# A change to a kernel

A Trainium2 kernel in Tile. Each change is traced through the code before it is run; then its result is given, and at the end why.

## The inputs

From the reference program:

~~~python
D_MODEL = 1024
BATCH = 1
SEQ = 512
DEPTH = 2
GRID_W = 64
CTX_LEN = 256
N_EVEN = (DEPTH + 1) // 2
N_ODD = DEPTH // 2
S5_WIDTH = D_MODEL // 2
S5_H = 16
S5_GROUPS = S5_WIDTH // S5_H
S5_P = 64
CONV_WIDTH = D_MODEL - S5_WIDTH
CONV_K = 31
IN_EVEN = S5_WIDTH + 2 * CONV_WIDTH
POOL_WINDOWS = (2, 4, 8, 16)
POOL_GROUPS = len(POOL_WINDOWS)
POOL_CH = D_MODEL // POOL_GROUPS
D_FF = 4 * D_MODEL
N_MOD = 6
EPS = 1e-6
DT_MIN = 1e-3
DT_MAX = 1e-1
LAMBDA_RE_MAX = -1e-4
kernel_name = 'hybrid_s5_conformer_pool_dit'
~~~

The reference program's inputs, by name, type and shape:

~~~text
x: float32 [1, 512, 1024]
c: float32 [1, 1024]
ctx: float32 [1, 256, 1024]
c_ctx: float32 [1024]
w_ada: float32 [2, 1024, 6144]
b_ada: float32 [2, 6144]
norm_mix_g: float32 [2, 1024]
norm_mlp_g: float32 [2, 1024]
w_in: float32 [1, 1024, 1536]
w_out: float32 [1, 1024, 1024]
s5_lam_re: float32 [1, 2, 32, 64]
s5_lam_im: float32 [1, 2, 32, 64]
s5_log_step: float32 [1, 2, 32]
s5_b_re: float32 [1, 2, 32, 64, 16]
s5_b_im: float32 [1, 2, 32, 64, 16]
s5_c_re: float32 [1, 2, 32, 16, 64]
s5_c_im: float32 [1, 2, 32, 16, 64]
s5_d: float32 [1, 512]
s5_w_glu: float32 [1, 512, 512]
conv_w: float32 [1, 31, 512]
conv_b: float32 [1, 512]
conv_ln_g: float32 [1, 512]
conv_ln_b: float32 [1, 512]
pool_w: float32 [1, 4, 256, 256]
pool_b: float32 [1, 4, 256]
pool_scale: float32 [1, 1024]
mlp_w1: float32 [2, 1024, 4096]
mlp_w2: float32 [2, 4096, 1024]
final_g: float32 [1024]
~~~

## The kernel

This version passes the check below. Parts that the changes do not touch are left out, as marked.

~~~python
import math
import numpy as np
import concourse.bass as bass
import concourse.tile as tile
from concourse import mybir
F32 = mybir.dt.float32
F32R = mybir.dt.float32r
I32 = mybir.dt.int32
AF = mybir.ActivationFunctionType
OP = mybir.AluOpType
PSUM = bass.MemoryType.PSUM
DRAM = bass.MemoryType.DRAM
D = 1024
L = 512
LC = 256
KT = 8
NG = 32
PH = 16
T = 8
NCH = L // T
NCC = LC // T
NJ = NCH + NCC
FF = 4096
EPS = 1e-6
CONVK = 31
WINS = (2, 4, 8, 16)
NLEV = 10
GQ = 4
NST = NG // GQ
VP = L + 31
X4 = L + 28
SLOT = 544
RING0 = (3, 2, 2)
RING1 = (4, 3, 3)
NTMP = 6
PACE = "000000001201010013323223210322001332222132021330"
ENG = dict(
# ... lines 38 to 46 left out
GLT = "mnsc"
WT = "cc"
YB = 1
AT = "c"
GWT = (("g", "g", "g", "g"), ("cv", "cv", "cv", "GT"))
REV = (1,)
CWH = ("h", "h", "h", "wraw")
WSEQ = ("1A", "0A", "0B", "1B")
NT = "m"
ZS = 1
UT = "smsmsmsm"
GTG = "mm"
KTG = "mn"
KQ = "P"
XQ = "P"
OQ = "P"
FOG = 2
FILL0 = ("v0 a3", "", "")
FILL = ("v1", "", "c0 v2 a2", "c1 c2 v3", "a3 y", "c3", "h k a4 n", "w7 z", "g w9 w9")
NREST = (1, 1, 1, 1, 2, 2, 2, 2)
NB = 16
LB = 5
CORD = ((), (), (), (0, 1), (2, 3, 4), (), (), (5, 6, 7))
SLOTS = dict(e=7, g=4, cv=3)
HALF = (slice(0, L // 2), slice(L // 2, L))
POOLSRC = (slice(0, 264), slice(264, L))
# ... lines 73 to 78 left out
GELU_C = 2.0 * math.sqrt(2.0 / math.pi)
SM = {}
# ... lines 81 to 85 left out
SMW = _o
def body(tc, I, out, dbg=None):
    nc = tc.nc
    V, S, G, PE = nc.vector, nc.scalar, nc.gpsimd, nc.tensor
    dma = nc.sync.dma_start
    def dq(t, i):
        return S.dma_start if t[i % len(t)] == "S" else dma
    def tt(e, o, a, b, op):
        e.tensor_tensor(o, a, b, op=op)
    def mul(e, o, a, b):
        e.tensor_tensor(o, a, b, op=OP.mult)
    def add(e, o, a, b):
        e.tensor_tensor(o, a, b, op=OP.add)
    def sub(e, o, a, b):
        e.tensor_tensor(o, a, b, op=OP.subtract)
    def ts(o, a, s1, op0, s2=None, op1=None):
        if s2 is None:
            V.tensor_scalar(o, a, s1, None, op0=op0)
        else:
            V.tensor_scalar(o, a, s1, s2, op0=op0, op1=op1)
    def stt(o, a, s, b, op0, op1):
        V.scalar_tensor_tensor(o, a, s, b, op0=op0, op1=op1)
    def f(ap):
        return ap.bitcast(F32)
    def E(what, i):
        t = ENG[what]
        return {"V": V, "G": G, "S": S}[t[i % len(t)]]
    def EC(what, i=0):
        return [E(what, 6 * i + k) for k in range(6)]
    def copy(e, o, a):
        if e is S:
            S.activation(o, a, AF.Copy)
        else:
            e.tensor_copy(o, a)
    def split(o_h, o_l, src, eh, el):
        copy(eh, o_h, src)
        sub(el, o_l, src, f(o_h))
    def mm3(ps, wh, wl, xh, xl, first, last):
        PE.matmul(ps, wh, xh, start=first, stop=False)
        PE.matmul(ps, wh, xl, start=False, stop=False)
        PE.matmul(ps, wl, xh, start=False, stop=last)
    with tc.tile_pool(name="persist", bufs=1) as P, tc.tile_pool(name="ps", bufs=1, space=PSUM) as PS:
        nh = P.tile([128, KT, L], F32R, name="nh")
        nl = P.tile([128, KT, L], F32R, name="nl")
        sm = P.tile([128, SMW], F32, name="sm")
        ident = P.tile([128, 128], F32, name="ident")
        ones = P.tile([128, 128], F32, name="ones")
        mod = P.tile([128, 2, 6, KT], F32, name="mod")
        def smv(n):
            o, w = SM[n]
            return sm[:, o:o + w]
# ... lines 137 to 139 left out
        def rsqrt_small(ps_ap, m, n, scale):
            x = P.tile([128, 4], F32, name="rs_x", tag="rs_x", bufs=2)[:m, :n]
            yi = P.tile([128, 4], I32, name="rs_y", tag="rs_y", bufs=2)[:m, :n]
            t = P.tile([128, 4], F32, name="rs_t", tag="rs_t", bufs=2)[:m, :n]
            y = f(yi)
            ts(x, ps_ap, scale, OP.mult, EPS, OP.add)
            ts(yi, x.bitcast(I32), -0.5, OP.mult, 1597463007.0, OP.add)
            for _ in range(3):
                mul(V, t, y, y)
                stt(t, x, -0.5, t, OP.mult, OP.mult)
                stt(y, t, 1.5, y, OP.add, OP.mult)
            return y
        def blocks(ntok):
            nj = -(-ntok // 128)
            while ntok % nj:
                nj += 1
            return nj, ntok // nj
        def bcast_rsqrt(sums, ntok, dim, tag="m"):
            nj, m = blocks(ntok)
            ps = bank("ps_ms", tag)
            for j in range(nj):
                for i, sq in enumerate(sums):
                    PE.matmul(ps[:m, j:j + 1], sq[:, j * m:(j + 1) * m], ones[:, 0:1], start=i == 0,
                              stop=i == len(sums) - 1)
            y = rsqrt_small(ps[:m, :nj], m, nj, 1.0 / dim)
            dg = tmp("dg")[:m, 0:ntok]
            mul(V, dg.rearrange("p (a b) -> p a b", a=nj), ident[:m, None, :m].to_broadcast([m, nj, m]),
                y[:, :, None].to_broadcast([m, nj, m]))
            pr = bank("ps_r", tag)
            PE.matmul(pr[:, :ntok], ones[:m], dg, start=True, stop=True)
            return pr[:, :ntok]
        def bank(nm, tag):
            return PS.tile([128, 512], F32, name=nm, tag=tag, bufs=dict(s=4, c=2, m=1, n=1)[tag])
        def tmp(nm, n=512, dt=F32):
            return P.tile([128, 512], dt, name=nm, tag="t", bufs=NTMP)[:, :n]
        def htile(nm, shape):
            return P.tile(shape, F32, name=nm, tag="H", bufs=1)
        dma(sm, I["sm"])
        G.memset(ones, 1.0)
        G.memset(ident, 0.0)
        G.affine_select(out=ident, in_=ident, compare_op=OP.not_equal, fill=1.0, base=0,
                        pattern=[[-1, 128]], channel_multiplier=1)
        class Ring:
            def __init__(self, pool, bufs):
                self.pool, self.bufs = pool, bufs
            def raw(self, src, shape):
                w = self.pool.tile([128] + list(shape), F32, name="wraw", tag="wraw", bufs=self.bufs[0])
                dma(w, src)
                return w
            def get(self, src, shape, eh=S, el=V):
                w = self.raw(src, shape)
                wh = self.pool.tile([128] + list(shape), F32R, name="whi", tag="whi", bufs=self.bufs[1])
                wl = self.pool.tile([128] + list(shape), F32R, name="wlo", tag="wlo", bufs=self.bufs[2])
                copy(eh, wh, w)
                a, b, c = (x if len(shape) == 2 else x.rearrange("p a b c d -> p (a b) c d") for x in (wl, w, wh))
                n = a.shape[1]
                for i in range(0, n, n // (2 if el is G else 1)):
                    sl = slice(i, i + n // (2 if el is G else 1))
                    sub(el, a[:, sl], b[:, sl], f(c[:, sl]))
                return wh, wl
        posr = smv("posr").rearrange("p (d r) -> p d r", d=4)
        posc = smv("posc").rearrange("p (d r) -> p d r", d=4)
        def load_x(t):
            for d0 in range(0, KT, 2):
                dma(t[:, d0:d0 + 2], I["xT"][:, d0:d0 + 2])
        def add_pos(e, t, d):
            hv = t[:, d].rearrange("p (r c) -> p r c", r=8)
            pe = posr[:, d, :, None] if d < 4 else posc[:, d - 4, None, :]
            add(e, hv, hv, pe.to_broadcast([128, 8, 64]))
        def sumsq(h, tk):
            n = tk.stop - tk.start
            acc = {}
            for d in range(KT):
                q = tmp("sq", n)
                S.activation(q, h[:, d, tk], AF.Square)
                c = E("sq", d)
                if c in acc:
                    add(E("sq", d), acc[c], acc[c], q)
                else:
                    acc[c] = q
            return list(acc.values())
        def norm_mod(h, tk, a, b, e):
            n = tk.stop - tk.start
            R = bcast_rsqrt(sumsq(h, tk), n, D)
            if "G" in ENG[e]:
                rb = tmp("rb", n)
                copy(S, rb, R)
            for d in range(KT):
                t = tmp("tn", n)
                x = E(e, d)
                mul(x, t, h[:, d, tk], rb if x is G else R)
                yield d, t, a(d), b(d)
        def mlp_norm(h, l, tk):
            for d, t, a, b in norm_mod(h, tk, lambda d: mod[:, l, 4, d:d + 1], lambda d: mod[:, l, 3, d:d + 1], "tn"):
                S.activation(t, t, AF.Identity, bias=b, scale=a)
                split(nh[:, d, tk], nl[:, d, tk], t, E("nc", d), E("nl", d))
        def out_proj(ring, h, d, parts, tk, tags="sc"):
            n = tk.stop - tk.start
            ps = bank("ps_o", tags[d % 2])[:, :n]
            for part in parts:
                wh, wl = ring.get(I["wout"][d, part], [4, 128], el=E("wo", 2 * d + part))
                for kt in range(4):
                    x = 4 * part + kt
                    mm3(ps, wh[:, kt], wl[:, kt], nh[:, x, tk], nl[:, x, tk],
                        part == parts[0] and kt == 0, part == parts[-1] and kt == 3)
            stt(h[:, d, tk], ps, mod[:, 0, 2, d:d + 1], h[:, d, tk], OP.mult, OP.add)
        def mixer0(P0):
            ring = Ring(P0, RING0)
            PG = P0.tile([128, 2, NG, T], F32, name="PG")
            PO = P0.tile([128, 2, NG, T], F32, name="PO")
            ph = P0.tile([128, 2, NLEV, NG], F32, name="ph")
            R8 = P0.tile([128, NG], F32, name="R8")
            EB = P0.tile([128, 2, NG, NB], F32, name="EB")
            Bb = P0.tile([128, 2, NG, PH], F32, name="Bb")
            Cc = P0.tile([128, 2, NG, PH], F32, name="Cc")
            dsk = P0.tile([PH, NG], F32, name="dsk")
            S2 = P0.tile([128, KT, 32], F32, name="S2")
            sel = P0.tile([128, 32], F32, name="sel")
            def w4(nm, tag, dt=F32, n=512):
                w = SLOT if tag == "cv" else 512
                return P0.tile([128, w], dt, name=nm, tag=tag, bufs=SLOTS[tag])[:, :n]
            lre = P0.tile([128, NG], F32, name="lre")
            lim = P0.tile([128, NG], F32, name="lim")
            lst = P0.tile([128, NG], F32, name="lst")
            dma(lst, I["lst"])
            dma(lre, I["lam"][:, 0])
            x0 = htile("x0", [128, KT, L])
            load_x(x0)
            ctx = P0.tile([128, KT, LC], F32, name="ctx", tag="A")
            G.memset(S2, 0.0)
            cs = P0.tile([128, 2, KT], F32, name="cs")
            cT = smv("c").rearrange("p (v k) -> p v k", v=2)
            S.activation(cs, cT, AF.Sigmoid)
            mul(V, S2[:, :, 0:2].rearrange("p k v -> p v k"), cT, cs)
            V.tensor_reduce(sel, ident.rearrange("p (j r) -> p r j", j=4), axis=mybir.AxisListType.X, op=OP.add)
            def ada_half(src):
                r = []
                for i in range(2):
                    w = w4("wah", "g")
                    dma(w.rearrange("p (k m) -> p k m", m=128), src[:, 4 * i:4 * i + 4])
                    r += [w[:, k * 128:k * 128 + 128] for k in range(4)]
                return r
            def ada_full(src):
                w = ring.raw(src, [KT, 128])
                return [w[:, k] for k in range(KT)]
            def ada_pe(srcs, ld, tag="n"):
                n = len(srcs)
                ws = [l(src) for l, src in zip(ld, srcs)]
                def go():
                    ps = bank("ps_ada", tag)
                    for i, w in enumerate(ws):
                        for kt in (0, 2, 4, 6, 1, 3, 5, 7):
                            j = kt // 2
                            PE.matmul(ps[32 * j:32 * j + 32, i * 128:i * 128 + 128], S2[:, kt, :], w[kt],
                                      start=kt % 2 == 0, stop=kt % 2 == 1, tile_position=(0, 32 * j))
                    a = P0.tile([128, 256], F32, name="ada", tag="ada", bufs=1)[:, :n * 128]
                    copy(S, a, ps[:, 0:n * 128])
                    p2 = ps[:, 256:256 + 2 * n]
                    for i in range(n):
                        PE.matmul(p2[:, 2 * i:2 * i + 2], a[:, i * 128:i * 128 + 128], sel[:, 0:2], start=True, stop=True)
                    return p2.rearrange("p (m v) -> p m v", v=2)
                return go
            scr = P0.tile([128, NG * 128], F32, name="scr", tag="U")
            used = [0]
            def small(n=NG, dt=F32):
                r = scr[:, used[0]:used[0] + n]
                used[0] += n
                return r.bitcast(dt) if dt is not F32 else r
            sx = P0.tile([128, 2, L], F32, name="sx", tag="ysb")
            Rs = [small(L), small(LC)]
            def norm_x():
                for d in range(KT):
                    add_pos(E("pos", d), x0, d)
                    if d < 2:
                        S.activation(sx[:, d], x0[:, d], AF.Square)
                    else:
                        q = w4("sq", "cv")
                        S.activation(q, x0[:, d], AF.Square)
                        add(V, sx[:, d % 2], sx[:, d % 2], q)
                add(V, sx[:, 0], sx[:, 0], sx[:, 1])
                copy(S, Rs[0], bcast_rsqrt([sx[:, 0]], L, D))
            def norm_c():
                qs = []
                for d in range(0, KT, 2):
                    q = w4("sq", "cv")
                    S.activation(q.rearrange("p (a b) -> p a b", a=2), ctx[:, d:d + 2], AF.Square)
                    if qs:
                        add(G, qs[0], qs[0], q)
                    qs.append(q)
                add(G, qs[0][:, 0:LC], qs[0][:, 0:LC], qs[0][:, LC:2 * LC])
                copy(S, Rs[1], bcast_rsqrt([qs[0][:, 0:LC]], LC, D))
            Br_, Bi_ = (P0.tile([128, NG * PH], F32, name="Bx", tag="K2", bufs=2) for _ in range(2))
            ux = [bank("ux", "s") for _ in range(4)]
            uc = [bank("uc", "c") for _ in range(2)]
            ab = P0.tile([128, KT, 2, 2], F32, name="ab")
            adas, wus = {}, {}
            def u_load(d):
# ... lines 337 to 345 left out
                if d == 3:
                    dma(Cc, I["C"])
                    dma(dsk, I["dsk"])
            def u_ada(d):
                p2 = adas[d]()
                bd = bada[:, 0].rearrange("p (m d) -> p m d", d=KT)[:, 0:2, d, None].to_broadcast([128, 2, 2])
                add(V, ab[:, d], p2, bd)
                ts(ab[:, d, 1], ab[:, d, 1], 1.0, OP.add, gv[:, 0, d:d + 1], OP.mult)
            whl = {}
            def u_mod(src, R, n, d, v, oh, ol, el):
                t = tmp("tn", n)
                mul(V, t, src, R)
                t2 = tmp("tm", n)
                S.activation(t2.rearrange("p (k c) -> p k c", k=T), t.rearrange("p (c k) -> p k c", k=T),
                             AF.Identity, bias=ab[:, d, 0, v:v + 1], scale=ab[:, d, 1, v:v + 1])
                split(oh, ol, t2, V, el)
            def u_mm(xh, xl, d, dst):
                wh, wl = whl[d]
                for i, ps in enumerate(dst):
                    ks = slice(128 * i, 128 * i + 128)
                    PE.matmul(ps, xh[:, ks], wh, start=d == 0, stop=False)
                    PE.matmul(ps, xh[:, ks], wl, start=False, stop=False)
                    PE.matmul(ps, xl[:, ks], wh, start=False, stop=d == KT - 1)
            def w_step(d):
                whl[d] = w4("wuh", "e", F32R), w4("wul", "e", F32R)
                split(*whl[d], wus[d], S, V)
            def x_step(d):
                u_mod(x0[:, d], Rs[0], L, d, 0, nh[:, d], nl[:, d], E("ul", d))
                u_mm(nh[:, d], nl[:, d], d, ux)
            def c_step(d):
                c2 = w4("c2", "cv", F32R)
                ch, cl = c2[:, 0:LC], c2[:, LC:2 * LC]
                u_mod(ctx[:, d], Rs[1], LC, d, 1, ch, cl, E("ucl", d))
                u_mm(ch, cl, d, uc)
            def expm(x, n, e_out, em_out):
                ki, kf, fr, p = small(n, I32), small(n), small(n), small(n)
                ts(x, x, -87.0, OP.max, 88.0, OP.min)
                ts(ki, x, LOG2E, OP.mult)
                V.tensor_copy(kf, ki)
                stt(fr, kf, -LN2H, x, OP.mult, OP.add)
                stt(fr, kf, -LN2L, fr, OP.mult, OP.add)
                ts(p, fr, 1.0 / math.factorial(7), OP.mult)
                for i in range(6, 0, -1):
                    stt(p, p, 1.0 / math.factorial(i), fr, OP.add, OP.mult)
                ts(ki, kf, 127.0, OP.add, 8388608.0, OP.mult)
                s = f(ki)
                if e_out is not None:
                    stt(e_out, p, 1.0, s, OP.add, OP.mult)
                if em_out is not None:
                    ts(em_out, s, -1.0, OP.add)
                    mul(V, p, p, s)
                    add(V, em_out, em_out, p)
            def cmul(e, orr, oi, ar, ai, br, bi, t):
                mul(e[0], orr, ar, br)
                mul(e[1], t, ai, bi)
                sub(e[2], orr, orr, t)
                mul(e[3], oi, ar, bi)
                mul(e[4], t, ai, br)
                add(e[5], oi, oi, t)
            dt_, a2, ea, em = small(), small(2 * NG), small(2 * NG), small(2 * NG)
            PW = small(2 * (T + 1) * NG).rearrange("p (r k q) -> p r k q", r=2, q=NG)
            def discretise():
                ts(lre, lre, -1e-4, OP.min)
                expm(lst, NG, dt_, None)
                mul(V, a2[:, 0:NG], lre, dt_)
                ts(a2[:, NG:2 * NG], a2[:, 0:NG], float(T), OP.mult)
                expm(a2, 2 * NG, ea, em)
                V.tensor_copy(R8, ea[:, NG:2 * NG])
                NA = 2 * NG
# ... lines 415 to 418 left out
                V.tensor_copy(mf, mi)
                stt(ang, mf, -PI2A, ang, OP.mult, OP.add)
                stt(ang, mf, -PI2B, ang, OP.mult, OP.add)
                stt(ang, mf, -PI2C, ang, OP.mult, OP.add)
                ts(ang, ang, 0.5, OP.mult)
                mul(V, z, ang, ang)
                ts(sn, z, 1.0 / math.factorial(13), OP.mult)
                for i in (11, 9, 7, 5, 3):
                    stt(sn, sn, (-1.0) ** ((i - 1) // 2) / math.factorial(i), z, OP.add, OP.mult)
                stt(sn, sn, 1.0, ang, OP.add, OP.mult)
                ts(co, z, 1.0 / math.factorial(12), OP.mult)
                for i in (10, 8, 6, 4, 2):
                    stt(co, co, (-1.0) ** (i // 2) / math.factorial(i), z, OP.add, OP.mult)
                ts(co, co, 1.0, OP.add)
                stt(ph[:, 1, 0:2].rearrange("p a b -> p (a b)"), sn, 2.0, co, OP.mult, OP.mult)
                stt(cm1, sn, -2.0, sn, OP.mult, OP.mult)
                ts(ph[:, 0, 0:2].rearrange("p a b -> p (a b)"), cm1, 1.0, OP.add)
                tph = small(2 * NG).rearrange("p (a b) -> p a b", a=2)
                for lv in range(2, LB + 2):
                    cmul(EC("ph"), ph[:, 0, lv], ph[:, 1, lv], ph[:, 0, lv - 1], ph[:, 1, lv - 1], ph[:, 0, lv - 1],
                         ph[:, 1, lv - 1], tph[:, 0])
                n, one, two = LB + 2, slice(LB, LB + 2), LB + 1
                pr, pi = (ph[:, x, two, None, :].to_broadcast([128, 2, NG]) for x in (0, 1))
                cmul(EC("ph"), ph[:, 0, n:n + 2], ph[:, 1, n:n + 2], ph[:, 0, one], ph[:, 1, one], pr, pi, tph)
                cmul(EC("ph"), ph[:, 0, n + 2], ph[:, 1, n + 2], ph[:, 0, n + 1], ph[:, 1, n + 1], ph[:, 0, LB],
# ... lines 444 to 453 left out
                while n < T:
                    pr, pi = (PW[:, x, n][:, None, :].to_broadcast([128, n, NG]) for x in (0, 1))
                    cmul([V] * 6, PW[:, 0, n + 1:2 * n + 1], PW[:, 1, n + 1:2 * n + 1], PW[:, 0, 1:n + 1],
                         PW[:, 1, 1:n + 1], pr, pi, tpw[:, :n * NG].rearrange("p (a b) -> p a b", a=n))
                    n *= 2
                den, t1, cfr, cfi = small(), small(), small(), small()
                mul(V, den, lre, lre)
                mul(V, t1, lim, lim)
                add(V, den, den, t1)
                V.reciprocal(den, den)
                mul(V, cfr, lmr, lre)
                mul(V, t1, lmi, lim)
                add(V, cfr, cfr, t1)
                mul(V, cfr, cfr, den)
                mul(V, cfi, lmi, lre)
                mul(V, t1, lmr, lim)
                sub(V, cfi, cfi, t1)
                mul(V, cfi, cfi, den)
                for ri in range(2):
                    copy(S, PG[64:128, ri], PW[64:128, ri, 7::-1, :].rearrange("p a b -> p b a"))
                    copy(S, PG[0:64, ri], PW[0:64, ri, 0:8, :].rearrange("p a b -> p b a"))
                    copy(S, PO[0:64, ri], PW[0:64, ri, 1:9, :].rearrange("p a b -> p b a"))
                    copy(S, PO[64:128, ri], PW[64:128, ri, 8:0:-1, :].rearrange("p a b -> p b a"))
                return cfr, cfi
            def discretise_b(cfr, cfi):
                def bc(ap):
                    return ap[:, :, None].to_broadcast([128, NG, PH])
                def gh(t):
                    return t.rearrange("p (g h) -> p g h", g=NG)
                t = gh(w4("tb", "cv")[:, :512])
                cmul(EC("bb"), Bb[:, 0], Bb[:, 1], gh(Br_), gh(Bi_), bc(cfr), bc(cfi), t)
            def phases():
                te = small(NG * NB // 2)
                G.memset(EB[:, 0, :, 0:1], 1.0)
                G.memset(EB[:, 1, :, 0:1], 0.0)
                n, lv = 1, 1
                while n < NB:
                    pr, pi = (ph[:, x, lv, :, None].to_broadcast([128, NG, n]) for x in (0, 1))
                    cmul(EC("eb"), EB[:, 0, :, n:2 * n], EB[:, 1, :, n:2 * n], EB[:, 0, :, 0:n], EB[:, 1, :, 0:n], pr, pi,
                         te[:, 0:NG * n].rearrange("p (q m) -> p q m", q=NG))
                    n *= 2
                    lv += 1
            def step_params(st):
                qs = slice(GQ * st, GQ * st + GQ)
                if st % 3 == 2:
                    Or, Oi = (hslice(2 * CWN + i * OW, OW).rearrange("p (q t h) -> p q t h", q=GQ, t=T + 2) for i in range(2))
                    Kt = hslice(2 * CWN + 2 * OW, GQ * T * PH)
                else:
                    Or, Oi = (P0.tile([128, GQ, T + 2, PH], F32, name=n, tag=n, bufs=2) for n in ("Or", "Oi"))
                    Kt = P0.tile([128, GQ * T * PH], F32, name="Kt", tag="K2", bufs=2)
                Kt = Kt.rearrange("p (q m) -> p q m", q=GQ)
                def pk(ap):
                    return ap[:, qs, :, None].to_broadcast([128, GQ, T, PH])
                def hk(ap):
                    return ap[:, qs, None, :].to_broadcast([128, GQ, T, PH])
                def v4(t):
                    return t.rearrange("p (q k h) -> p q k h", q=GQ, k=T)
                gr = w4("gr", "g")
                gi = w4("gi", "g")
                t = v4(w4("tg", "g"))
                cmul(EC("g", st), v4(gr), v4(gi), pk(PG[:, 0]), pk(PG[:, 1]), hk(Bb[:, 0]), hk(Bb[:, 1]), t)
                GT = P0.tile([128, GQ, 2, 128], F32, name="GT", tag="GT", bufs=1)
                for qp in range(GQ // 2):
                    ps = bank("ps_g", GTG[qp])
                    for q2 in range(2):
                        for ri in range(2):
                            qq = qp * 2 + q2
                            PE.transpose(ps[:, (q2 * 2 + ri) * 128:(q2 * 2 + ri + 1) * 128],
                                         (gr, gi)[ri][:, qq * 128:(qq + 1) * 128], ident)
                    copy(S, GT[:, qp * 2:qp * 2 + 2].rearrange("p a b c -> p (a b c)"), ps)
                Er = P0.tile([128, GQ, NJ], F32, name="Er", tag="Er", bufs=2)
                Ei = P0.tile([128, GQ, NJ], F32, name="Ei", tag="Ei", bufs=2)
                te = w4("te", "g")
                copy(S, Er[:, :, 0:NB], EB[:, 0, qs])
                copy(S, Ei[:, :, 0:NB], EB[:, 1, qs])
                na = NJ // NB - 1
                full = [128, GQ, na, NB]
                pr, pi = (ph[:, x, LB:LB + na, qs].rearrange("p a q -> p q a")[:, :, :, None].to_broadcast(full) for x in (0, 1))
                er, ei = (EB[:, x, qs, None, :].to_broadcast(full) for x in (0, 1))
                cmul(EC("e", st), *(t[:, :, NB:NJ].rearrange("p q (a b) -> p q a b", a=na) for t in (Er, Ei)), er, ei, pr, pi,
                     te[:, 0:GQ * na * NB].rearrange("p (q a b) -> p q a b", q=GQ, a=na))
                Rt = P0.tile([128, GQ, NJ], F32, name="Rt", tag="Rt", bufs=1)
                G.memset(Rt[:, :, 0:1], 0.0)
                copy(S, Rt[:, :, 1:NJ], R8[:, qs][:, :, None].to_broadcast([128, GQ, NJ - 1]))
                t = v4(w4("to", "g"))
                om = slice(1, T + 1)
                cmul(EC("o", st), Or[:, :, om], Oi[:, :, om], pk(PO[:, 0]), pk(PO[:, 1]), hk(Cc[:, 0]), hk(Cc[:, 1]), t)
                S.activation(Oi[:, :, om], Oi[:, :, om], AF.Copy, scale=-1.0)
                for lo, x in ((0, 0), (64, T + 1)):
                    copy(S, Or[lo:lo + 64, :, x], Cc[lo:lo + 64, 0, qs])
                    S.activation(Oi[lo:lo + 64, :, x], Cc[lo:lo + 64, 1, qs], AF.Copy, scale=-1.0)
                kf, kb = bank("ps_k", KTG[0]), bank("ps_k", KTG[1])
                for qq in range(GQ):
                    q = GQ * st + qq
                    for lo, ps, t0 in ((0, kf, 0), (64, kb, 2)):
                        for ri, Ox in ((0, Or), (1, Oi)):
                            PE.matmul(ps[32 * qq:32 * qq + PH, 0:T * PH],
                                      Bb[lo:lo + 64, ri, q],
                                      Ox[lo:lo + 64, qq, t0:t0 + T].rearrange("p a b -> p (a b)"), start=ri == 0,
                                      stop=ri == 1, tile_position=(lo, 32 * qq))
                n = (T - 1) * PH
                stage = P0.tile([PH, GQ, 15 * PH], F32, name="stage", tag="stage", bufs=1)
                for qq in range(GQ):
                    r = slice(32 * qq, 32 * qq + PH)
                    copy(S, stage[:, qq, 0:n], kb[r, 0:n])
                    copy(S, stage[:, qq, n:], kf[r, 0:T * PH])
                    q = GQ * st + qq
                    stt(stage[:, qq, n:n + PH], ident[0:PH, 0:PH], dsk[:, q:q + 1], stage[:, qq, n:n + PH], OP.mult, OP.add)
                    add(V, stage[:, qq, n:n + PH], stage[:, qq, n:n + PH], kb[r, n:n + PH])
                for k in range(T):
                    dq(KQ, k)(Kt[16 * k:16 * k + 16], stage[:, :, PH * k:PH * k + T * PH])
                return dict(Or=Or, Oi=Oi, Kt=Kt, GT=GT, Er=Er, Ei=Ei, Rt=Rt)
            def step_main(st, W, ysb):
                q0 = GQ * st
                vs = []
                for ri in range(2):
                    ps = bank("ps_v", "s")
                    for qq in range(GQ):
                        o = ps[:, qq * NJ:(qq + 1) * NJ]
                        g = W["GT"][:, qq, ri]
                        PE.matmul(o[0:64], g[:, 0:64], U[:, q0 + qq, 0:NJ], start=True, stop=True, tile_position=(0, 0))
                        PE.matmul(o[64:128], g[:, 64:128], U[:, q0 + qq, 127:31:-1], start=True, stop=True,
                                  tile_position=(0, 64))
                    vs.append(ps[:, 0:GQ * NJ].rearrange("p (q j) -> p q j", q=GQ))
                def wj(nm, n=NJ):
                    return w4(nm, "e")[:, 0:GQ * n].rearrange("p (q j) -> p q j", q=GQ)
                def wpair(nm):
                    t = w4(nm, "e").rearrange("p (x q j) -> p x q j", x=2, q=GQ)
                    return t[:, 0], t[:, 1]
                rr, ri_, tv, tw = wj("rr"), wj("ri"), wj("tv"), wj("tw")
                mul(V, rr, vs[0], W["Er"])
                mul(V, tv, vs[1], W["Ei"])
                add(E("ra", 2 * st), rr, rr, tv)
                mul(V, ri_, vs[1], W["Er"])
                mul(V, tw, vs[0], W["Ei"])
                sub(E("ra", 2 * st + 1), ri_, ri_, tw)
                def fl(x):
                    return x.rearrange("p q j -> p (q j)")
                V.tensor_tensor_scan(fl(rr), fl(W["Rt"]), fl(rr), initial=0.0, op0=OP.mult, op1=OP.add)
                V.tensor_tensor_scan(fl(ri_), fl(W["Rt"]), fl(ri_), initial=0.0, op0=OP.mult, op1=OP.add)
                js = slice(NCC - 1, NJ - 1)
                sc = wpair("sc")
                for i, (a, b, op) in enumerate((("Er", "Ei", OP.subtract), ("Ei", "Er", OP.add))):
                    (x, y), s_ = wpair("ua"), sc[i]
                    mul(E("um", 4 * st + 2 * i), x, W[a][:, :, js], rr[:, :, js])
                    mul(E("um", 4 * st + 2 * i + 1), y, W[b][:, :, js], ri_[:, :, js])
                    if REV[st % len(REV)]:
                        tt(E("ua", 4 * st + 2 * i), x, x, y, op)
                        copy(S, s_[0:64], x[0:64])
                        copy(S, s_[64:128, :, NCH - 1::-1], x[64:128])
                    else:
                        tt(E("ua", 4 * st + 2 * i), s_[0:64], x[0:64], y[0:64], op)
                        tt(E("ua", 4 * st + 2 * i + 1), s_[64:128, :, NCH - 1::-1], x[64:128], y[64:128], op)
                ps = bank("ps_y", "s")
                for i in range(GQ // 2):
                    for x in range(3):
                        for gh in range(2):
                            qq = i * 2 + gh
                            lh = (U[:, q0 + qq, NCC:NJ], sc[0][:, qq], sc[1][:, qq])[x]
                            rh = (W["Kt"][:, qq], W["Or"][:, qq, 1:T + 1].rearrange("p a b -> p (a b)"),
                                  W["Oi"][:, qq, 1:T + 1].rearrange("p a b -> p (a b)"))[x]
                            PE.matmul(ps[64 * gh:64 * gh + 64, i * 128:(i + 1) * 128], lh, rh, start=x == 0,
                                      stop=x == 2, tile_position=(0, 64 * gh))
                ni = GQ // 2
                i0 = (st % (NST // 2)) * ni
                S.activation(ysb[:, :, i0:i0 + ni].rearrange("p k i h -> p i k h"),
                             ps[:, 0:ni * 128].rearrange("p (i k h) -> p i k h", i=ni, k=T), AF.Copy)
            def y_out(bb, ysb):
                xs = [w4("yx", "e"), w4("yx", "e")]
                for k4 in range(2):
                    ps = bank("ps_t", "s")
                    for k in range(4):
                        PE.transpose(ps[:, k * 128:(k + 1) * 128],
                                     ysb[:, k4 * 4 + k].rearrange("p i h -> p (i h)"), ident)
                    for gh in range(2):
                        dst = xs[gh].rearrange("p (c k) -> p k c", k=T)[:, k4 * 4:k4 * 4 + 4]
                        src = ps.rearrange("p (k g c) -> p g k c", k=4, g=2)[:, gh]
                        copy(S, dst, src)
                for gh in range(2):
                    x = xs[gh]
# ... lines 634 to 644 left out
            def vgt(j):
                pss = []
                for m in range(2):
                    wh, wl = ring.get(I["win_vg"][2 * j + m], [KT, 128], el=E("wv", 2 * j + m))
                    ps = bank("ps_vg", "c")
                    for kt in range(KT):
                        mm3(ps, wh[:, kt], wl[:, kt], nh[:, kt], nl[:, kt], kt == 0, kt == KT - 1)
# ... lines 652 to 660 left out
            def conv(j, vp):
# ... lines 662 to 664 left out
                CW = hslice(j % 2 * CWN, CWN) if CWH[j] == "h" else P0.tile([128, CWN], F32, name="CW", tag=CWH[j], bufs=RING0[0])
                CW = CW.rearrange("p (a b c) -> p a b c", a=4, b=8)
                mul(G, CW.rearrange("p a b c -> p (a b) c"), cw[:, j, :, None].to_broadcast([128, 32, 32]),
                    sel[:, None, :].to_broadcast([128, 32, 32]))
                ps = bank("ps_cv", "c")
                for tg in range(8):
                    for cg in range(4):
                        PE.matmul(ps[32 * cg:32 * cg + 32], CW[:, cg, tg], x4[:, cg, 4 * tg:4 * tg + L],
                                  start=tg == 0, stop=tg == 7, tile_position=(0, 32 * cg))
                c = cvt[:, 4 * X4 + j * L:4 * X4 + (j + 1) * L]
                S.activation(c, ps, AF.Identity, bias=cv[:, 0, j:j + 1])
                return c
            def conv_norm(cacc):
# ... lines 678 to 680 left out
                add(G, s, s, t)
                pm = bank("ps_mu", NT)
                PE.matmul(pm, ones, s, start=True, stop=True)
                mu = tmp("mu")
                S.activation(mu, pm, AF.Copy, scale=1.0 / 512)
# ... lines 686 to 695 left out
                R = bcast_rsqrt([s2], L, 512, NT)
# ... lines 697 to 705 left out
            def gt_tile():
                return P0.tile([128, GQ * 256], F32R, name="gw", tag="GT", bufs=1)[:, 0:512]
            def glu_load():
                for j in range(4):
                    w = ring.raw(I["wglu"][j], [4, 128]).rearrange("p a b -> p (a b)")
                    wh, wl = (w4("gw", t[j], F32R) if t[j] != "GT" else gt_tile() for t in GWT)
                    split(wh, wl, w, S, E("wg", j))
                    gw.append([t.rearrange("p (a b) -> p a b", a=4) for t in (wh, wl)])
            def glu_gate():
                pss = [bank("ps_gl", GLT[j]) for j in range(4)]
                def mms(j, ks, terms, first, last):
                    wh, wl = gw[j]
                    for k in ks:
                        for i, t in enumerate(terms):
                            PE.matmul(pss[j], wl[:, k] if t == "l" else wh[:, k], nl[:, k] if t == "x" else nh[:, k],
                                      start=first and k == ks[0] and i == 0, stop=last and k == ks[-1] and i == len(terms) - 1)
                for j in range(4):
                    mms(j, (0, 1), "hlx", True, False)
                for j in range(4):
                    mms(j, (2, 3), "hl", False, False)
                glu = []
                for j in range(4):
# ... lines 728 to 736 left out
            QS = []
# ... lines 738 to 761 left out
            Z = P0.tile([96, NG, T, PH], F32, name="Z", tag="A")
            U = P0.tile([128, NG, 128], F32, name="U", tag="U")
# ... lines 764 to 783 left out
            CWN = 4 * 8 * 32
            OW = GQ * (T + 2) * PH
            def hslice(o, n):
                return hx[:, o:o + n]
            cvt = P0.tile([128, 4 * X4 + 4 * L], F32, name="cvt", tag="A")
            x4 = cvt[:, 0:4 * X4].rearrange("p (c t) -> p c t", c=4)
            cw = smv("cw").rearrange("p (j x) -> p j x", j=4)
            def ada_rest(m, d):
                p2 = ada_pe([I["wada0b"][m - 2, d], I["wada0b"][m - 2, d + 1]], (ada_full, ada_full), AT)()
                add(V, mod[:, 0, m, d:d + 2], p2[:, :, 0], bada[:, 0, m * KT + d:m * KT + d + 2])
# ... lines 794 to 830 left out
            for st in range(NST):
                if st % (NST // 2) == 0:
                    ysbs.append(P0.tile([128, T, 8, PH], F32, name="ysb", tag=("ysb", "ysb2")[st * 2 // NST if YB == 2 else 0]))
# ... lines 834 to 841 left out
        with tc.tile_pool(name="pre", bufs=1) as P0:
            EPOS = (V, G, V, G, V, G, V, G)
            h, oparts = mixer0(P0)
        with tc.tile_pool(name="main", bufs=1, reuse_waits="tile") as M:
            crow = M.tile([128, D], F32, name="crow", tag="junk")
            csil = M.tile([128, D], F32, name="csil", tag="csil")
# ... lines 848 to 856 left out
            def ada_dve(l, m, d, idx):
                w = ring.raw(I["wadaT"][idx], [D])
                junk = M.tile([128, D], F32, name="junk", tag="junk", bufs=1)
                r = M.tile([128, 1], F32, name="adr", tag="adr", bufs=4)
                V.scalar_tensor_tensor(junk, w, 1.0, csil, op0=OP.mult, op1=OP.mult, accum_out=r)
                ts(mod[:, l, m, d:d + 1], r, bada[:, l, m * KT + d:m * KT + d + 1], OP.add)
            def take(pace=list(PACE)):
                for _ in range(int(pace.pop(0)) if pace else len(jobs)):
                    if jobs:
                        jobs.pop(0)()
            def big(nm, shape, dt=F32R):
                return M.tile([128, 8 * 528], dt, name=nm, tag=nm[:2], bufs=2)[:, 0:math.prod(shape)].rearrange(
                    "p (%s) -> p %s" % ((" ".join("abcdef"[:len(shape)]),) * 2),
                    **dict(zip("abcdef", shape)))
            hid = {}
            def up(l, q, tk=slice(0, L), el="w"):
# ... lines 873 to 876 left out
                for i in range(8):
# ... lines 878 to 881 left out
                    t = M.tile([128, 512], F32, name="rl", tag="rl", bufs=3)[:, :n]
# ... lines 883 to 888 left out
                    take()
            def down(l, q, tk=slice(0, L), el="w"):
                n = tk.stop - tk.start
                hh, hl = hid[q]
                for d in range(KT):
                    wh, wl = ring.get(I["w2"][l, q, d], [8, 128], el=E(el, d))
                    ps = bank("ps_2", "sc"[d % 2])[:, :n]
                    for i in range(8):
                        mm3(ps, wh[:, i], wl[:, i], hh[:, i, tk], hl[:, i, tk], i == 0, i == 7)
                    stt(h[:, d, tk], ps, mod[:, l, 5, d:d + 1], h[:, d, tk], OP.mult, OP.add)
                    take()
            def run(l, order):
                for fn, q in order:
                    fn(l, q)
                    if fn is down:
                        del hid[q]
            def fin_sc(l, m, gi):
                ts(mod[:, l, m], mod[:, l, m], 1.0, OP.add)
                mul(V, mod[:, l, m], mod[:, l, m], gv[:, gi])
            gs = M.tile([128, 2, KT], F32, name="gs")
            def fin_pool():
                mul(V, gs[:, 0], mod[:, 1, 2], smv("psc"))
                mul(V, gs[:, 1], gs[:, 0], smv("pb"))
            mlp_norm(h, 0, HALF[1])
            dma(crow, I["crow"].to_broadcast([128, D]))
            S.activation(csil, crow, AF.Sigmoid)
            mul(V, csil, csil, crow)
# ... lines 916 to 922 left out
            PWT = (("junk", "csil"), ("pw0", "pw1"))
            pw = []
            for i in range(2):
                w = ring.raw(I["pw"][2 * i:2 * i + 2].rearrange("g p m k c -> p g m k c"), [2, 2, 2, 128])
                pw.append([M.tile([128, 2, 2, 2, 128], F32R, name="pw", tag=t, bufs=1) for t in PWT[i]])
                split(*pw[i], w, S, V)
            xps = M.tile([128, KT, 288], F32, name="xps")
            G.memset(xps[:, :, 8:16], 0.0)
            G.memset(xps[:, :, 280:288], 0.0)
            def pool_half(x):
                src, tk = POOLSRC[x], HALF[x]
                n, ns = tk.stop - tk.start, src.stop - src.start
                for d, t, a, b in norm_mod(h, src, lambda d: mod[:, 1, 1, d:d + 1], lambda d: mod[:, 1, 0, d:d + 1], "tp"):
# ... lines 936 to 940 left out
                    if x:
                        copy(S, xp[:, 16:32], xp[:, 264:280])
                    S.activation(xp[:, 16 + 16 * x:16 + 16 * x + ns], t, AF.Identity, bias=b, scale=a)
                    S.activation(h[:, d, src], h[:, d, src], AF.Identity, bias=gs[:, 1, d:d + 1])
                    lo = (16, 24)[x] - left
                    cur, w, width = xp[:, lo:lo + n + win - 1], 1, n + win - 1
                    while w < win:
                        width -= w
                        nxt = M.tile([128, 272], F32, name="xs", tag="xs", bufs=3)[:, :width]
# ... lines 950 to 952 left out
                    y = tmp("py", n)
                    x0 = xp[:, lo + left:lo + left + n]
                    stt(y, cur, 1.0 / win, x0, OP.mult, OP.subtract)
                    ne, o = (left, 0) if x == 0 else (right, n - right)
                    if ne:
                        tm = M.tile([128, 8], F32, name="pe", tag="pe", bufs=2)[:, :ne]
# ... lines 959 to 961 left out
                for gi in range(4):
                    wh, wl = (p[:, gi % 2] for p in pw[gi // 2])
                    for m in range(2):
                        d = 2 * gi + m
                        ps = bank("ps_p", "mn"[d % 2])[:, :n]
                        for k2 in range(2):
                            mm3(ps, wh[:, m, k2], wl[:, m, k2], nh[:, 2 * gi + k2, tk], nl[:, 2 * gi + k2, tk],
                                k2 == 0, k2 == 1)
                        stt(h[:, d, tk], ps, gs[:, 0, d:d + 1], h[:, d, tk], OP.mult, OP.add)
            up(0, 3, POOLSRC[0])
            down(0, 2, POOLSRC[0])
# ... lines 973 to 987 left out
            for tk in HALF:
# ... lines 989 to 993 left out
                R = bcast_rsqrt(sums, n, D)
                for i, d in enumerate(range(0, KT, FOG)):
                    t = h[:, d:d + FOG, tk]
                    mul(V, t, t, R[:, None, :].to_broadcast([128, FOG, n]))
                    dq(OQ, i)(out[:, d:d + FOG, tk], t)
EDGE = {0: (0, 0, 0), 1: (1, 3, 0), 2: (4, 8, 0), 3: (11, 19, 0)}
def edge(gi, side, n, cnt):
    base = EDGE[gi][side]
    return cnt[:, base:base + n]
def edge_table():
    tab = np.zeros(32, np.float32)
    for gi, win in enumerate(WINS):
        left = win // 2
        right = win - 1 - left
        for t in range(left):
            tab[EDGE[gi][0] + t] = 1.0 / (min(t + right, L - 1) - max(t - left, 0) + 1)
        for i in range(right):
            t = L - right + i
            tab[EDGE[gi][1] + i] = 1.0 / (min(t + right, L - 1) - max(t - left, 0) + 1)
    return tab
def pos_tables():
    quarter = D // 4
    omega = (1.0 / (10000.0 ** (np.arange(quarter, dtype=np.float32) / quarter))).astype(np.float32)
    def emb(n):
        ang = np.arange(n, dtype=np.float32)[:, None] * omega[None, :]
        e = np.concatenate([np.sin(ang), np.cos(ang)], axis=-1).astype(np.float32)
        return np.ascontiguousarray(e.T.reshape(4, 128, n).transpose(1, 0, 2)).reshape(128, 4 * n)
    return emb(8), emb(64)
def layout(inp):
    a = {k: np.asarray(v) for k, v in inp.items()}
    X = {}
    def feat(v):
        return v.reshape(-1, 128).T
    X["xT"] = a["x"][0].T.reshape(KT, 128, L).transpose(1, 0, 2)
    X["ctxT"] = a["ctx"][0].T.reshape(KT, 128, LC).transpose(1, 0, 2)
    X["crow"] = a["c"].reshape(1, D)
    posr, posc = pos_tables()
    parts = {
        "c": np.concatenate([feat(a["c"][0]), feat(a["c_ctx"])], axis=1),
        "bada": np.concatenate([feat(a["b_ada"][0]), feat(a["b_ada"][1])], axis=1),
        "g": np.concatenate([feat(v) for v in (a["norm_mix_g"][0], a["norm_mlp_g"][0], a["norm_mix_g"][1],
                                               a["norm_mlp_g"][1], a["final_g"])], axis=1),
        "posr": posr, "posc": posc,
        "cw": np.pad(a["conv_w"][0], ((0, 1), (0, 0))).reshape(8, 4, 4, 4, 32).transpose(1, 4, 2, 3, 0).reshape(128, 128),
        "cv": np.concatenate([feat(a["conv_b"][0]), feat(a["conv_ln_g"][0]), feat(a["conv_ln_b"][0])], axis=1),
        "pb": feat(a["pool_b"][0].reshape(-1)), "psc": feat(a["pool_scale"][0]),
        "cnt": np.broadcast_to(edge_table()[None], (128, 32)),
    }
    X["sm"] = np.concatenate([parts[n] for n in SM], axis=1)
    wa = a["w_ada"].reshape(2, KT, 128, 6, KT, 128)
    X["wada0"] = wa[0][:, :, 0:2].transpose(3, 2, 1, 0, 4)
    X["wada0b"] = wa[0][:, :, 2:5].transpose(2, 3, 1, 0, 4)
    wt = a["w_ada"].transpose(0, 2, 1)
    X["wadaT"] = np.concatenate([wt[0, 5 * D:].reshape(KT, 128, D), wt[1].reshape(6 * KT, 128, D)], axis=0)
    perm = [(2 * bb + gh) * 8 + i for bb in range(2) for i in range(8) for gh in range(2)]
    win = a["w_in"][0]
    wu = win[:, :512].reshape(KT, 128, NG, PH)[:, :, perm]
    X["win_u"] = wu.reshape(KT, 128, 512)
    wv = win[:, 512:].reshape(KT, 128, 2, 4, 128)
    X["win_vg"] = wv[:, :, ::-1].transpose(3, 2, 1, 0, 4).reshape(8, 128, KT, 128)
    X["wout"] = a["w_out"][0].reshape(2, 4, 128, KT, 128).transpose(3, 0, 2, 1, 4)
    X["wglu"] = a["s5_w_glu"][0].reshape(4, 128, 4, 128).transpose(2, 1, 0, 3)
    def lanes(v):
        return v[0][:, perm].transpose(0, 2, 1).reshape(128, NG)
    X["lam"] = np.stack([lanes(a["s5_lam_re"]), lanes(a["s5_lam_im"])], axis=1)
    ls = a["s5_log_step"][0][:, perm]
    X["lst"] = np.broadcast_to(ls[:, None, :], (2, 64, NG)).reshape(128, NG)
    def bl(v):
        return v[0][:, perm].transpose(0, 2, 1, 3).reshape(128, NG * PH)
    def cl(v):
        return v[0][:, perm].transpose(0, 3, 1, 2).reshape(128, NG, PH)
    X["B"] = np.stack([bl(a["s5_b_re"]), bl(a["s5_b_im"])], axis=1)
    X["C"] = np.stack([cl(a["s5_c_re"]), cl(a["s5_c_im"])], axis=1)
    dg = a["s5_d"][0].reshape(NG, PH)[perm]
    X["dsk"] = dg.T
    X["pw"] = a["pool_w"][0].reshape(4, 2, 128, 2, 128).transpose(0, 2, 3, 1, 4)
    X["w1"] = a["mlp_w1"].reshape(2, KT, 128, 32, 128).transpose(0, 3, 2, 1, 4)
    X["w2"] = a["mlp_w2"].reshape(2, 4, 8, 128, KT, 128).transpose(0, 1, 4, 3, 2, 5)
    return {k: np.ascontiguousarray(v) for k, v in X.items()}
def kernel(**inputs):
    import concourse.bacc as _bacc
    import concourse.tile as _tile
    from concourse.bass_utils import run_bass_kernel_spmd as _run
    nc = _bacc.Bacc("TRN2", target_bir_lowering=False, num_devices=1)
    X = layout(inputs)
    arrays, aps = {}, {}
    for name, v in X.items():
        arrays[f"in_{name}"] = v
        aps[name] = nc.dram_tensor(f"in_{name}", v.shape, mybir.dt.from_np(v.dtype), kind="ExternalInput").ap()
    o = nc.dram_tensor("out_0", (128, KT, L), F32, kind="ExternalOutput").ap()
    with _tile.TileContext(nc, schedule_with_timeline_sim=True) as tc:
        body(tc, aps, o)
    r = _run(nc, [arrays], core_ids=[0])
    y = r.results[0]["out_0"]
    return np.ascontiguousarray(y.transpose(2, 1, 0).reshape(1, L, D))
~~~

## The check

Each version is built for the chip and then run in the instruction-level simulator with its race detector on. The run must end, and the outputs must be finite and agree with the reference within bounds. A version can fail by a data race, a semaphore race, a deadlock, NaN or inf, wrong values, a read of memory that it has not written, or a refusal by the build. The simulator fills memory that was never written with NaN and refuses most reads of bytes that still belong to an earlier tile. Tile gives a tile its slot at its first write; tiles of one tag take their slots in the order in which the code first writes them, while other ready work may be reordered; a deadlock over slots is found when the kernel is built.

## Change 1, to the kernel above

~~~diff
--- before.py
+++ after.py
@@ -253,6 +253,7 @@
             Bb = P0.tile([128, 2, NG, PH], F32, name="Bb")
             Cc = P0.tile([128, 2, NG, PH], F32, name="Cc")
             dsk = P0.tile([PH, NG], F32, name="dsk")
+            Dd = P0.tile([PH, NG, PH], F32, name="Dd")
             S2 = P0.tile([128, KT, 32], F32, name="S2")
             sel = P0.tile([128, 32], F32, name="sel")
             def w4(nm, tag, dt=F32, n=512):
@@ -481,6 +482,7 @@
                 def gh(t):
                     return t.rearrange("p (g h) -> p g h", g=NG)
                 t = gh(w4("tb", "cv")[:, :512])
+                mul(V, Dd, ident[0:PH, None, 0:PH].to_broadcast([PH, NG, PH]), dsk[:, :, None].to_broadcast([PH, NG, PH]))
                 cmul(EC("bb"), Bb[:, 0], Bb[:, 1], gh(Br_), gh(Bi_), bc(cfr), bc(cfi), t)
             def phases():
                 te = small(NG * NB // 2)
@@ -543,23 +545,24 @@
                     copy(S, Or[lo:lo + 64, :, x], Cc[lo:lo + 64, 0, qs])
                     S.activation(Oi[lo:lo + 64, :, x], Cc[lo:lo + 64, 1, qs], AF.Copy, scale=-1.0)
                 kf, kb = bank("ps_k", KTG[0]), bank("ps_k", KTG[1])
-                for qq in range(GQ):
-                    q = GQ * st + qq
-                    for lo, ps, t0 in ((0, kf, 0), (64, kb, 2)):
-                        for ri, Ox in ((0, Or), (1, Oi)):
-                            PE.matmul(ps[32 * qq:32 * qq + PH, 0:T * PH],
-                                      Bb[lo:lo + 64, ri, q],
-                                      Ox[lo:lo + 64, qq, t0:t0 + T].rearrange("p a b -> p (a b)"), start=ri == 0,
-                                      stop=ri == 1, tile_position=(lo, 32 * qq))
                 n = (T - 1) * PH
                 stage = P0.tile([PH, GQ, 15 * PH], F32, name="stage", tag="stage", bufs=1)
+                for lo, ps, t0 in ((64, kb, 2), (0, kf, 0)):
+                    for qq in range(GQ):
+                        q = GQ * st + qq
+                        r = slice(32 * qq, 32 * qq + PH)
+                        for ri, Ox in ((0, Or), (1, Oi)):
+                            PE.matmul(ps[r, 0:T * PH], Bb[lo:lo + 64, ri, q],
+                                      Ox[lo:lo + 64, qq, t0:t0 + T].rearrange("p a b -> p (a b)"), start=ri == 0,
+                                      stop=ri == 1 and lo == 64, tile_position=(lo, 32 * qq), skip_group_check=True)
+                        if lo:
+                            copy(S, stage[:, qq, 0:T * PH], kb[r, 0:T * PH])
                 for qq in range(GQ):
                     r = slice(32 * qq, 32 * qq + PH)
-                    copy(S, stage[:, qq, 0:n], kb[r, 0:n])
+                    for i, x in enumerate((stage[:, qq, n:n + PH], Dd[:, GQ * st + qq])):
+                        PE.matmul(kf[r, 0:PH], ident[0:PH, 0:PH], x, start=False, stop=i == 1,
+                                  tile_position=(0, 32 * qq), skip_group_check=True)
                     copy(S, stage[:, qq, n:], kf[r, 0:T * PH])
-                    q = GQ * st + qq
-                    stt(stage[:, qq, n:n + PH], ident[0:PH, 0:PH], dsk[:, q:q + 1], stage[:, qq, n:n + PH], OP.mult, OP.add)
-                    add(V, stage[:, qq, n:n + PH], stage[:, qq, n:n + PH], kb[r, n:n + PH])
                 for k in range(T):
                     dq(KQ, k)(Kt[16 * k:16 * k + 16], stage[:, :, PH * k:PH * k + T * PH])
                 return dict(Or=Or, Oi=Oi, Kt=Kt, GT=GT, Er=Er, Ei=Ei, Rt=Rt)
@@ -1074,7 +1077,7 @@
     import concourse.bacc as _bacc
     import concourse.tile as _tile
     from concourse.bass_utils import run_bass_kernel_spmd as _run
-    nc = _bacc.Bacc("TRN2", target_bir_lowering=False, num_devices=1)
+    nc = _bacc.Bacc("TRN2", target_bir_lowering=False, num_devices=1, dynamic_dma_scratch_size=2048)
     X = layout(inputs)
     arrays, aps = {}, {}
     for name, v in X.items():
~~~

### Trace

1. Hunks in order.
- Hunk 1: new SBUF tile `Dd` [16, 32, 16] F32 in `P0`, 32·16·4 = 2048 B per partition.
- Hunk 2: in `discretise_b`, a VectorE `mul` writes `Dd` from `ident` and `dsk`.
- Hunk 3: in `step_params`, the `kb` matmuls (bank tag `KTG[1]`="n") come first, each `qq` followed by a ScalarE copy of 128 columns into `stage`. The `kf` matmuls (tag "m") follow without `stop`. Two identity matmuls per `qq` add `stage[:, qq, n:n+PH]` and `Dd[:, q]` into `kf[r, 0:PH]`. The `stt` and `add` on VectorE go.
- Hunk 4: `dynamic_dma_scratch_size=2048` on `Bacc`.

2. Values, with n = 7·16 = 112 and `stage` rows of 240. Before the change: `stage[0:112]` = kb[0:112], `stage[112:240]` = kf[0:128], and `stage[112:128]` gets diag(dsk[:, q]) + kb[112:128].
After: `copy(S, stage[:, qq, 0:T * PH], kb[r, 0:T * PH])` puts kb[0:128] into columns 0:128. The identity matmul gives ident.T @ x = x, so kf[r, 0:16] becomes kf + kb[112:128] + Dd[:, q]. `copy(S, stage[:, qq, n:], kf[r, 0:T * PH])` then overwrites 112:240.
`Dd[p, g, h]` = ident[p, h]·dsk[p, g], the same diagonal as the old `stt`. The index `GQ * st + qq` is 0..3 at st=0, 16..19 at st=4 and 28..31 at st=7, inside NG=32. The sums match.

3. Do the `start=False` matmuls add or overwrite in `kf`? The Trainium skill, "PSUM — Partial Sum Buffer", states that a first matmul clears the written-bits over its bank only on the quadrants it writes, and any matmul write sets the bits of its columns.
- qq=0, ri=0 clears quadrant 0 and writes columns 0:128; ri=1 adds.
- qq=1, 2, 3 clear quadrants 1, 2, 3 only (partitions 32, 64, 96 onward, 16 each).
- At the identity matmuls, the bits for columns 0:16 are set in all four quadrants, so both add.
`kf` holds the single "m" slot until its last copy, so no other `start=True` matmul reaches that bank in between. Accumulation is intact.

4. Row tiles per bank. The same page warns that TensorE writes from different row tiles into one bank collide. `kb` is written only with `tile_position=(64, 32*qq)`. `kf` is written with `(0, 32*qq)` by the 64-row `Bb` matmuls and by the new 16-row identity matmuls. All writers of `kf` start at row 0, and `ident[0:PH, 0:PH]`, `stage` and `Dd` sit on partitions 0:16, matching row position 0. The output start 32·qq matches the column position. The contraction drops from 64 to 16 rows on the same bytes. Matmuls start and complete in program order, and the row start is unchanged, so no second row tile enters the bank.

5. ScalarE reading `kb` while TensorE writes it. Trip qq=0: two matmuls into kb[0:16], then the copy. Trip qq=1 writes kb[32:48] in the same bank, another quadrant. Tile serialises same-bank pairs of two engines within a tensor, so the qq=1 matmuls wait for copy 0. That group is closed first, since `stop=ri == 1 and lo == 64` holds at ri=1.
In `kf`, copy qq=0 reads quadrant 0 after `stop=i == 1`, while quadrants 1–3 are still open groups. The partitions read belong to the closed group, and `skip_group_check=True` is on every one of these matmuls. What the builder does with that keyword is not printed, and the Trainium skill does not say.

6. Hazards on `stage[:, qq, 112:128]`. ScalarE writes it, TensorE reads it as moving operand, then ScalarE overwrites it. The overwrite reads `kf[r, 0:128]`, which that same matmul writes, so it follows the read by a true dependency as well as by Tile's tracking. The `Kt` DMAs read columns 16k:16k+128, k=0..7, ending at 240; all are written. With `bufs=1`, step st+1's first copy waits for the eight DMAs of step st to release the slot, as before.

7. Deadlock over slots. First writes change from m-then-n to n-then-m. Earlier in the step, `ps_g` uses `GTG="mm"` and is drained by the `GT` copies. `kb` is now released after four copies that need only the `stage` slot, and `kf` after four more. The `stage` slot is freed by DMAs needing a `K2` or `hx` destination, unchanged. `kb` no longer waits on `kf` of its own step, so holding "n" while waiting for that step's `kf` does not arise. The removed `stt` and `add` take only VectorE waits on `stage`, `dsk` and `kb` with them; the DMAs now depend on the ScalarE copies alone.

8. Who writes `dsk` before `Dd` reads it? `dma(dsk, I["dsk"])` is traced in `u_load` under `if d == 3:`. The read moves from `step_params` to `discretise_b`. The calls of `u_load` and `discretise_b` lie in the left-out lines 738–761, so their order is not shown. If `discretise_b` were traced before `u_load(3)`, the `mul` would read unwritten bytes. The printed lines show only that `discretise_b` also needs `Br_`, `Bi_` and the results of `discretise`. This suspicion stays open.
`Dd` itself is written in the function that writes `Bb`, and `step_params` reads `Bb`, so `Dd` is written before its first matmul.

9. Legality of the new `mul`. Both SBUF inputs start at partition 0, one quadrant, so it is not an instruction of the hang pattern; its neighbour `cmul` writes `Bb`, disjoint bytes. The broadcasts match the form of the `dg` product: three dims, F32. The identity matmuls use F32 on both operands, K=16, M=16, N=16, within one bank.

10. Space and scratch. `Dd` adds 2048 B per partition. The Trainium skill, "SBUF — State Buffer", gives the 16 KiB scratch as the SWDGE descriptor ring; at 2048 B it frees 14336 B, net 12288 B gained. The printed DMAs go through `nc.sync.dma_start` or `S.dma_start`, both HWDGE, which do not use that ring. No GpSimd DMA is printed; the left-out parts could hold one. The full SBUF total cannot be formed.

11. Weighing. No printed line leads to a fault. Ranked possibilities: a read of unwritten `dsk` if the unseen call order is unfavourable (step 8); a build refusal over the scratch size, the keyword or the open groups (steps 5, 10); a bank conflict from the 64-row and 16-row writers of `kf` (step 4). The riskiest new access is the `start=False` accumulation into `kf[r, 0:PH]`, closed by `start=ri == 0` clearing only quadrant `qq` and `tile_position=(0, 32 * qq)` keeping the same row tile. The forecast is a pass.

Verdict before the run: it passes the check (chance of passing: 64 in 100).

### Result

The version passed the check. It also gave the right result on a Trainium2 chip.

## Why change 1 passed

A near version failed with a data race:

~~~text
PsumBankConflict: PSUM bank conflict (core 0): PE WRITE(ps_k_1043) and the earlier PE WRITE(ps_k_1043) both use PSUM bank 7, partitions 0-31, and nothing orders them: the earlier instruction is PE instruction #368 and engine PE is only synchronized with PE instructions through #361. PSUM collision: two Tensor Engine matmuls from different row tiles (stationary operands at SBUF partitions 64 and 0, tiling mode 64x32) write the same PSUM bank quadrant (partitions 0-15 and 0-15) without ordering. The PE array runs different row tiles of one tiling mode concurrently; on trn2 this is NRT error 1004 (PSUM_COLLISION) at 4 or more fp32 columns per matmul and silently wrong sums at 1-2 columns.
[cut]
~~~

From that version to this one:

~~~diff
--- before.py
+++ after.py
@@ -545,19 +545,23 @@
                     copy(S, Or[lo:lo + 64, :, x], Cc[lo:lo + 64, 0, qs])
                     S.activation(Oi[lo:lo + 64, :, x], Cc[lo:lo + 64, 1, qs], AF.Copy, scale=-1.0)
+                kf, kb = bank("ps_k", KTG[0]), bank("ps_k", KTG[1])
                 n = (T - 1) * PH
-                kk = bank("ps_k", KTG[0])
                 stage = P0.tile([PH, GQ, 15 * PH], F32, name="stage", tag="stage", bufs=1)
+                for lo, ps, t0 in ((64, kb, 2), (0, kf, 0)):
+                    for qq in range(GQ):
+                        q = GQ * st + qq
+                        r = slice(32 * qq, 32 * qq + PH)
+                        for ri, Ox in ((0, Or), (1, Oi)):
+                            PE.matmul(ps[r, 0:T * PH], Bb[lo:lo + 64, ri, q],
+                                      Ox[lo:lo + 64, qq, t0:t0 + T].rearrange("p a b -> p (a b)"), start=ri == 0,
+                                      stop=ri == 1 and lo == 64, tile_position=(lo, 32 * qq), skip_group_check=True)
+                        if lo:
+                            copy(S, stage[:, qq, 0:T * PH], kb[r, 0:T * PH])
                 for qq in range(GQ):
-                    q = GQ * st + qq
                     r = slice(32 * qq, 32 * qq + PH)
-                    for lo, c0, t0 in ((64, 0, 2), (0, n, 0)):
-                        for ri, Ox in ((0, Or), (1, Oi)):
-                            PE.matmul(kk[r, c0:c0 + T * PH], Bb[lo:lo + 64, ri, q],
-                                      Ox[lo:lo + 64, qq, t0:t0 + T].rearrange("p a b -> p (a b)"),
-                                      start=lo == 64 and ri == 0, stop=False, tile_position=(lo, 32 * qq),
-                                      skip_group_check=True)
-                    PE.matmul(kk[r, n:n + PH], ident[0:PH, 0:PH], Dd[:, q], start=False, stop=True,
-                              tile_position=(0, 32 * qq), skip_group_check=True)
-                    copy(S, stage[:, qq], kk[r, 0:15 * PH])
+                    for i, x in enumerate((stage[:, qq, n:n + PH], Dd[:, GQ * st + qq])):
+                        PE.matmul(kf[r, 0:PH], ident[0:PH, 0:PH], x, start=False, stop=i == 1,
+                                  tile_position=(0, 32 * qq), skip_group_check=True)
+                    copy(S, stage[:, qq, n:], kf[r, 0:T * PH])
                 for k in range(T):
                     dq(KQ, k)(Kt[16 * k:16 * k + 16], stage[:, :, PH * k:PH * k + T * PH])
~~~

The place most likely to break is the sum of the backward term, the forward term and the diagonal in PSUM. The deciding rule stands in the Trainium skill, "PSUM — Partial Sum Buffer": two TensorE writes from different row tiles of one tiling mode into one bank and quadrant collide. The near version's message states the same rule.

The near version used one bank, `kk = bank("ps_k", KTG[0])`, and ran `for lo, c0, t0 in ((64, 0, 2), (0, n, 0))` into `kk[r, c0:c0 + T * PH]`. The message names stationary operands at partitions 64 and 0, tiling mode 64x32, output partitions 0-15. That fits the `Bb[lo:lo + 64, ri, q]` matmuls at qq=0, likely the second `lo=64` one and the first `lo=0` one.

This version keeps `kf, kb = bank("ps_k", KTG[0]), bank("ps_k", KTG[1])`, as the original kernel did. `kb` is written only from row 64 and `kf` only from row 0. The backward columns 112:128 travel through ScalarE into `stage` and re-enter `kf` by an identity matmul at `tile_position=(0, 32 * qq)`. These `start=False` matmuls add, because `start=ri == 0` clears only quadrant `qq` and later writes set the bits again. The chip run confirms the sums.

The trace in hindsight. Step 4 decided it: `kb` only at row 64, `kf` only at row 0, the separation that the near version lacked. Step 3 closed the accumulation.

Step 8 rested on left-out calls of `u_load` and `discretise_b`. The pass settles that `dsk` is written before `Dd` reads it. Step 10 could not form the space total or exclude an unprinted GpSimd DMA, and step 5 could not say what `skip_group_check=True` does. The build accepted the keyword, the open groups and the 2048 scratch. The doubt over 64-row and 16-row writers of `kf` is settled by the simulator pass and the right result on the chip.

To carry over. When a change moves an addition from VectorE into PSUM accumulation, list the `tile_position` row of every matmul that writes each bank and quadrant. Matmuls from different row tiles of one tiling mode that would write one bank and quadrant need separate banks or quadrants, or an explicit ordering.
